# A change to a kernel

A Trainium2 kernel in Tile. Each change is traced through the code before it is run; then its result is given, and at the end why.

## The inputs

From the reference program:

~~~python
D_MODEL = 1024
BATCH = 1
SEQ = 256
DEPTH = 2
HEAD_DIM = 64
A_HEADS = 6
A_KV_HEADS = 2
A_GROUP = A_HEADS // A_KV_HEADS
A_WIDTH = A_HEADS * HEAD_DIM
A_KV_DIM = A_KV_HEADS * HEAD_DIM
WINDOW = 128
BLOCK = 128
SSM_WIDTH = D_MODEL // 4
SSM_GROUP_CH = 16
SSM_GROUPS = SSM_WIDTH // SSM_GROUP_CH
SSM_STATE = 64
DT_MIN = 1e-3
DT_MAX = 1e-1
MLA_HEADS = 6
MLA_NOPE = 64
MLA_ROPE = 32
MLA_V = 64
MLA_Q_RANK = 192
MLA_KV_RANK = 128
MLA_WIDTH = MLA_HEADS * MLA_V
ROPE_BASE = 10000.0
MIX_WIDTH = A_WIDTH + SSM_WIDTH + MLA_WIDTH
IN_SIZES = [A_WIDTH, A_KV_DIM, A_KV_DIM, SSM_WIDTH, MLA_Q_RANK, MLA_KV_RANK, MLA_ROPE]
IN_COLS = sum(IN_SIZES)
N_EXPERT_GROUPS = 4
EXPERTS_PER_GROUP = 8
TOP_K = 2
D_EXPERT = D_MODEL // 4
EPS = 1e-6
NEG_INF = -1e30
kernel_name = "hymba_style_hybrid_encoder"
~~~

The reference program's inputs, by name, type and shape:

~~~text
x: float32 [1, 256, 1024]
ln1_g: float32 [2, 1024]
w_in: float32 [2, 1024, 1248]
attn_sink: float32 [2, 6]
ssm_lam_re: float32 [2, 2, 16, 64]
ssm_lam_im: float32 [2, 2, 16, 64]
ssm_log_dt: float32 [2, 2, 16]
ssm_b_re: float32 [2, 2, 16, 64, 16]
ssm_b_im: float32 [2, 2, 16, 64, 16]
ssm_c_re: float32 [2, 2, 16, 16, 64]
ssm_c_im: float32 [2, 2, 16, 16, 64]
ssm_d: float32 [2, 256]
ssm_w_glu: float32 [2, 256, 512]
ssm_b_glu: float32 [2, 512]
mla_q_norm_g: float32 [2, 192]
mla_w_uq: float32 [2, 192, 576]
mla_kv_norm_g: float32 [2, 128]
mla_w_ukv: float32 [2, 128, 768]
out_g_attn: float32 [2, 384]
out_g_ssm: float32 [2, 256]
out_g_mla: float32 [2, 384]
w_out: float32 [2, 1024, 1024]
ln2_g: float32 [2, 1024]
w_router_group: float32 [2, 1024, 4]
b_router_group: float32 [2, 4]
w_router_expert: float32 [2, 1024, 32]
b_router_expert: float32 [2, 32]
w_gate: float32 [2, 4, 8, 1024, 256]
w_up: float32 [2, 4, 8, 1024, 256]
w_down: float32 [2, 4, 8, 256, 1024]
final_g: float32 [1024]
~~~

## The kernel

This version passes the check below. Parts that the changes do not touch are left out, as marked.

~~~python
import math
from contextlib import ExitStack
import numpy as np
import concourse.bass as bass
import concourse.tile as tile
from concourse import mybir
from concourse.bass import ds
from concourse._compat import with_exitstack
F32 = mybir.dt.float32
F32R = mybir.dt.float32r
BF = mybir.dt.bfloat16
I32 = mybir.dt.int32
U32 = mybir.dt.uint32
AF = mybir.ActivationFunctionType
OP = mybir.AluOpType
AX = mybir.AxisListType
L = 2
D = 1024
T = 256
NE = 32
CAP = 64
GE = 4
EPS = 1e-6
MAGIC = 12582912.0
INV2PI = 1.0 / (2.0 * math.pi)
PI_A = 6.28125
PI_B = 2.0 * math.pi - 6.28125
PI_LO = 3.1415925
MAXU = 8
NPAGE = 13
WORK = 8
C_ID, C_DIST, C_COS, C_SIN, C_IOTA, C_P, C_TRI, C_Q, C_E5, C_ID2 = 0, 128, 512, 544, 576, 704, 706, 834, 962, 972
C_N = 1004
V_LN1, V_LN2, V_GA, V_GS, V_GM, V_BG, V_QG, V_KG, V_SINK, V_RB, V_D = 0, 8, 16, 19, 21, 24, 28, 30, 31, 43, 83
V_N = 91
def constants():
# ... lines 37 to 43 left out
    for tt in range(2):
# ... lines 45 to 56 left out
def pack(a):
# ... lines 58 to 61 left out
    hp = np.concatenate([np.r_[c * 64:(c + 1) * 64, (3 + c) * 64:(4 + c) * 64] for c in range(3)])
    v = np.zeros((L, 128, V_N), np.float32)
    for l in range(L):
        def cols(vec):
            return vec.reshape(-1, 128).T
# ... lines 67 to 79 left out
        v[l, :, V_D:V_D + 8] = np.tile(a["ssm_d"][l].reshape(8, 32).T, (4, 1))
# ... lines 81 to 85 left out
    def kp(m):
        return m.reshape(L, 8, 128, -1).transpose(0, 2, 1, 3)
# ... lines 88 to 118 left out
def hybrid_encoder_kernel(ctx, tc, I, out, dbg=None):
    nc = tc.nc
    V, S, G, PE = nc.vector, nc.scalar, nc.gpsimd, nc.tensor
    cp = ctx.enter_context(tc.tile_pool(name="cp", bufs=1))
    ring = ctx.enter_context(tc.tile_pool(name="ring", bufs=NPAGE))
    psp = ctx.enter_context(tc.tile_pool(name="psp", bufs=8, space=bass.MemoryType.PSUM))
    def ps(name):
        return psp.tile([128, 512], F32, tag="ps", name=name)
# ... lines 127 to 148 left out
    st = {"next": 0, "live": 0, "tiles": {}, "layer": 0, "reserve": WORK}
    def pump():
        while st["next"] < len(chunks):
            key, parts = chunks[st["next"]]
            res = WORK if key[0] > st["layer"] else st["reserve"]
            if st["live"] + max(res, 0) >= NPAGE:
                break
            t = ring.tile([128, 2048], F32, tag="pg", name="pg")
            for shp, view, src in parts:
                n = int(np.prod(shp))
                tv = t[:, :n]
                if len(shp) == 2:
                    tv = tv.rearrange("p (a b) -> p a b", a=shp[0])
                else:
                    tv = tv.rearrange("p (a b c) -> p a b c", a=shp[0], b=shp[1])
                nc.sync.dma_start(view(tv), src)
            st["tiles"][key] = tv
            st["next"] += 1
            st["live"] += 1
    def page(*key):
        return st["tiles"][key]
    def done(*keys):
        for k in keys:
            del st["tiles"][k]
            st["live"] -= 1
        pump()
    def work_page(name):
        assert st["live"] < NPAGE, name
        st["live"] += 1
        st["reserve"] -= 1
        return ring.tile([128, 2048], F32, tag="pg", name=name)
    def work_done(n, reserve=None):
        st["live"] -= n
        if reserve is not None:
            st["reserve"] = reserve
        pump()
    x = cp.tile([128, 2, D], F32, name="x")
    for tt in range(2):
        nc.sync.dma_start(x[:, tt, :], I["x"][tt * 128:(tt + 1) * 128, :])
    cst = cp.tile([128, C_N], F32, name="cst")
    nc.sync.dma_start(cst, I["cst"])
    vec = cp.tile([128, L, V_N], F32, name="vec")
    nc.sync.dma_start(vec, I["vec"].rearrange("l p n -> p l n"))
    small = {}
    def load_sp(l):
        small["sp"] = cp.tile([128, 1072], F32, tag="sp", name="sp")
        nc.sync.dma_start(small["sp"], I["sp"][l])
    def load_small(l):
        for n, src, shape in (("uqa", I["w_uq"][l, :128, :], [128, 576]), ("uqb", I["w_uq"][l, 128:, :], [64, 576]),
                              ("ukv", I["w_ukv"][l], [128, 768]), ("glu", I["w_glu"][l], [128, 2, 512]),
                              ("wr", I["w_r"][l], [128, 8, 40])):
            small[n] = cp.tile(shape, F32, tag=n, name=n)
            nc.sync.dma_start(small[n], src)
    ident = cst[:, C_ID:C_ID + 128]
    iota = cst[:, C_IOTA:C_IOTA + 128]
    neghalf = cp.tile([128, 8], F32, name="neghalf")
    G.memset(neghalf, -0.5)
    ones = cp.tile([128, 128], F32, name="ones")
    G.memset(ones, 1.0)
    halfpi = cp.tile([128, 1], F32, name="halfpi")
    G.memset(halfpi, math.pi / 2)
    tri = cp.tile([128, 128], BF, name="tri")
    onesb = cp.tile([128, 128], BF, name="onesb")
    G.memset(onesb, 1.0)
    def rstd(dst, sums, inv_n):
        n = dst.shape[1]
        G.tensor_scalar(dst, sums, inv_n, EPS, op0=OP.mult, op1=OP.add)
        G.tensor_tensor(dst, dst, neghalf[:, :n], OP.pow)
    flip = [0]
    def copy(dst, src, scale=None):
        flip[0] ^= 1
        if flip[0]:
            if scale is None:
                S.copy(dst, src)
            else:
                S.activation(dst, src, AF.Copy, scale=scale)
        else:
            if scale is None:
                V.tensor_copy(dst, src)
            else:
                V.tensor_scalar(dst, src, scale, None, op0=OP.mult)
    def transpose(dst, src):
        PE.transpose(dst, src, ident[:src.shape[0], :src.shape[0]])
    def mixer(l):
        st["layer"], st["reserve"] = l, WORK
        with tc.tile_pool(name=f"mx{l}", bufs=1, reuse_waits="tile") as mp:
            vc = vec[:, l, :]
            def tl(shape, tag, name=None, dt=F32, bufs=1):
                return mp.tile(shape, dt, tag=tag, name=name or tag, bufs=bufs)
            def sm(name, shape=(16,)):
                return tl([128] + list(shape), name)
            def halves(t, shape):
                n = int(np.prod(shape))
                pat = {2: "p (a b) -> p a b", 3: "p (a b c) -> p a b c"}[len(shape)]
                kw = dict(a=shape[0]) if len(shape) == 2 else dict(a=shape[0], b=shape[1])
                return [t[:, 1024 * i:1024 * i + n].rearrange(pat, **kw) for i in range(2)]
# ... lines 245 to 249 left out
            rstd(r1, ssq, 1.0 / D)
            xT = tl([128, 8, T], "xT")
            for k in range(0, 8, 2):
                p = ps("xtp")
# ... lines 254 to 257 left out
                for j in range(2):
                    copy(xT[:, k + j, :], p[:, 256 * j:256 * j + 256], vc[:, V_LN1 + k + j:V_LN1 + k + j + 1])
            dg = tl([128, 2, 128], "dg")
            rbp = ps("rbp")
            for tt in range(2):
                G.tensor_scalar(dg[:, tt, :], ident, r1[:, tt:tt + 1], None, op0=OP.mult)
                PE.matmul(rbp[:, 128 * tt:128 * tt + 128], ones, dg[:, tt, :], start=True, stop=True)
            rb = tl([128, T], "rb")
            S.copy(rb, rbp[:, :T])
# ... lines 267 to 272 left out
            def reduce_angle(r, a, tmp):
                V.tensor_scalar(tmp, a, INV2PI, MAGIC, op0=OP.mult, op1=OP.add)
                V.tensor_scalar(tmp, tmp, MAGIC, None, op0=OP.subtract)
                V.scalar_tensor_tensor(r, tmp, -PI_A, a, op0=OP.mult, op1=OP.add)
                V.scalar_tensor_tensor(r, tmp, -PI_B, r, op0=OP.mult, op1=OP.add)
            def sincos(sn, cs, r, tmp):
                V.tensor_scalar(r, r, PI_LO, -PI_LO, op0=OP.min, op1=OP.max)
                V.scalar_tensor_tensor(tmp, r, -1.0, r, op0=OP.mult, op1=OP.max)
                S.activation(sn, r, AF.Sin)
                S.activation(cs, tmp, AF.Sin, scale=-1.0, bias=halfpi)
            def d4(t, n):
                return t.rearrange("p (d t o) -> p d t o", d=2, o=1).to_broadcast([128, 2, 8, n])
# ... lines 285 to 321 left out
            def b16(t):
                return t.unsqueeze(2).to_broadcast([128, 16, 16])
            bbr, bbi, bt = sm("bbr", (16, 16)), sm("bbi", (16, 16)), sm("bt", (16, 16))
            V.tensor_tensor(bbr, br, b16(fr), OP.mult)
            V.tensor_tensor(bt, bi, b16(fi), OP.mult)
            V.tensor_tensor(bbr, bbr, bt, OP.subtract)
            V.tensor_tensor(bbi, bi, b16(fr), OP.mult)
            V.tensor_tensor(bt, br, b16(fi), OP.mult)
            V.tensor_tensor(bbi, bbi, bt, OP.add)
            uT = tl([128, 2, T], "uT")
            wu = page(l, "u")
            for c in range(2):
# ... lines 334 to 336 left out
                V.tensor_tensor(uT[:, c, :], p[:, :T], rb, OP.mult)
            done((l, "u"))
            u4p = ps("u4p")
            for j in range(4):
                for i in range(8):
                    PE.matmul(u4p[32 * j:32 * j + 32, 64 * i:64 * i + 64], ident[:, 32 * (i % 4):32 * (i % 4) + 32],
                              uT[:, i // 4, :].rearrange("p (q j) -> p j q", j=4)[:, j, :],
                              start=True, stop=True, tile_position=(0, 32 * j))
            u4 = tl([128, 8, 64], "u4")
            S.copy(u4.rearrange("p i q -> p (i q)"), u4p)
            q2 = cst[:, C_Q:C_Q + 128].rearrange("p (d o q) -> p d o q", d=2, o=1).to_broadcast([128, 2, 8, 64])
# ... lines 348 to 353 left out
            def rot_tables():
                ta, tb = halves(pg_w, (16, 64))
                tcc, _ = halves(pg_v, (16, 64))
                V.tensor_tensor(ta.rearrange("p (d t) q -> p d t q", d=2), q2, d4(r4, 64), OP.mult)
                reduce_angle(tb, ta, tcc)
                sincos(rs, rc, tb, tcc)
                G.tensor_copy(dec, m4.unsqueeze(2).to_broadcast([128, 16, 64]))
                G.memset(dec[:, 0:8, 0:1], 0.0)
                G.memset(dec[:, 8:16, 63:64], 0.0)
# ... lines 363 to 370 left out
            def s5_ops(d):
                tsl = slice(8 * d, 8 * d + 8)
                sl = slice(3, None, -1) if d == 0 else slice(4, 0, -1)
                if d == 0:
                    G.memset(pg_g, 0.0)
                def pw(t, sl, n):
                    return t[:, tsl, sl].unsqueeze(3).to_broadcast([128, 8, n, 16])
                def bc(t, n):
                    return t[:, tsl, :].unsqueeze(2).to_broadcast([128, 8, n, 16])
                def cmul(dst, n, terms, op):
                    m1, m2 = halves(pg_w, (8, n, 16))
                    (a1, b1), (a2, b2) = terms
                    G.tensor_tensor(m1, a1, b1, OP.mult)
                    V.tensor_tensor(m2, a2, b2, OP.mult)
                    for hf in range(2):
                        p = slice(64 * hf, 64 * hf + 64)
                        V.tensor_tensor(dst[p, :, :, 16 * hf:16 * hf + 16], m1[p], m2[p], op)
# ... lines 388 to 422 left out
            def s5_scan(d, sps):
                tsl = slice(8 * d, 8 * d + 8)
                def fl(t):
                    return t[:, tsl, :].rearrange("p t q -> p (t q)")
                def rot(sr, si, outr, outi, neg):
                    ma, mb, mc, md = (pg_v[:, 512 * i:512 * i + 512] for i in range(4))
                    V.tensor_tensor(ma, sr, fl(rc), OP.mult)
                    V.tensor_tensor(mb, si, fl(rs), OP.mult)
                    V.tensor_tensor(outr, ma, mb, OP.add if neg else OP.subtract)
                    V.tensor_tensor(mc, si if neg else fl(zi), fl(rc), OP.mult)
                    V.tensor_tensor(md, sr, fl(rs), OP.mult)
                    V.tensor_tensor(outi, mc, md, OP.subtract if neg else OP.add)
# ... lines 435 to 449 left out
            def proj_nat():
                w0, w1 = page(l, "nat", 0), page(l, "nat", 1)
                for tt in range(2):
                    p = ps("natp")
                    for k in range(8):
                        PE.matmul(p[:, :480], xT[:, k, 128 * tt:128 * tt + 128], (w0 if k < 4 else w1)[:, k % 4, :],
                                  start=(k == 0), stop=(k == 7))
                    S.activation(va[:, tt, :], p[:, :128], AF.Copy, scale=r1[:, tt:tt + 1])
                    S.activation(nat[:, tt, :], p[:, 128:480], AF.Copy, scale=r1[:, tt:tt + 1])
                done((l, "nat", 0), (l, "nat", 1))
            qaT = tl([128, 3, T], "qaT")
            kaT = tl([128, T], "kaT")
            def proj_qk():
                for c in range(4):
                    wq = page(l, "qk", c // 2)
                    p = ps("qkp")
                    for k in range(8):
                        PE.matmul(p[:, :T], wq[:, k, 128 * (c % 2):128 * (c % 2) + 128], xT[:, k, :],
                                  start=(k == 0), stop=(k == 7))
                    V.tensor_tensor(qaT[:, c, :] if c < 3 else kaT, p[:, :T], rb, OP.mult)
                done((l, "qk", 0), (l, "qk", 1))
# ... lines 471 to 498 left out
            def finish(c, n, g, k, vg, src):
                V.tensor_scalar(hT[:, k, :], src, vc[:, vg + c:vg + c + 1], None, op0=OP.mult)
                if c == 0:
                    S.activation(sqs[g], src, AF.Square)
                else:
                    S.activation(sq[:, c - 1, :], src, AF.Square)
                    G.tensor_tensor(sqs[g], sqs[g], sq[:, c - 1, :], OP.add)
            def group_rstd(g, w):
                p = ps("sgp")
                for tt in range(2):
                    PE.matmul(p[:, tt:tt + 1], sqs[g][:, 128 * tt:128 * tt + 128], ones[:, 0:1], start=True, stop=True)
                V.tensor_copy(rg[:, g, :], p[:, 0:2])
                rstd(rg[:, g, :], rg[:, g, :], 1.0 / w)
# ... lines 512 to 633 left out
                yp = ps("yp")
# ... lines 635 to 675 left out
            def out_proj(g, k0, n):
                for tt in range(2):
                    for hf in range(2):
                        p = ps("op")
                        for k in range(n):
                            kk = k0 + k
                            PE.matmul(p, hT[:, kk, 128 * tt:128 * tt + 128],
                                      page(l, "o", kk // 2)[:, kk % 2, 512 * hf:512 * hf + 512],
                                      start=(k == 0), stop=(k == n - 1))
                        xs = x[:, tt, 512 * hf:512 * hf + 512]
                        V.scalar_tensor_tensor(xs, p, rg[:, g, tt:tt + 1], xs, op0=OP.mult, op1=OP.add)
            def twelve(a, b):
                return [(a if i < 8 else b)[:, 256 * (i % 8):256 * (i % 8) + 256] for i in range(12)]
# ... lines 689 to 699 left out
            PA = twelve(work_page("PA0"), work_page("PA1"))
# ... lines 701 to 709 left out
            PM = twelve(work_page("PM0"), work_page("PM1"))
# ... lines 711 to 725 left out
    def moe(l):
        with tc.tile_pool(name=f"moe{l}", bufs=1, reuse_waits="tile") as mo:
            vc = vec[:, l, :]
            xk = x.rearrange("p t (d k) -> p t k d", k=8)
            def mt(shape, name, dt=F32, tag=None, bufs=1):
                return mo.tile(shape, dt, tag=tag or name, name=name, bufs=bufs)
            ssq, r2 = mt([128, 2], "ssq2"), mt([128, 2], "r2")
            junk = mt([128, D], "jk", tag="yl", bufs=2)
            wr = mt([128, 8, 40], "wrg")
            V.tensor_tensor(wr, small["wr"], vc[:, V_LN2:V_LN2 + 8].unsqueeze(2).to_broadcast([128, 8, 40]), OP.mult)
            xT = mt([128, 8, T], "xT2", tag="xe", bufs=2)
            lg = mt([128, 2, 40], "lg")
            lp = ps("lp")
# ... lines 739 to 782 left out
            def onehot(g):
                P = mt([128, 2, GE, CAP], "oh", F32R, bufs=2)
                V.tensor_tensor(P, iota[:, 0:CAP].unsqueeze(1).unsqueeze(1).to_broadcast([128, 2, GE, CAP]),
                                rk[:, :, GE * g:GE * g + GE].unsqueeze(3).to_broadcast([128, 2, GE, CAP]), OP.is_equal)
                return P, mt([128, 8, GE, CAP], "xe", bufs=2), mt([128, 2, GE, CAP], "pgt", bufs=2)
            def weigh(g, P, pgt):
                G.tensor_tensor(pgt, P.bitcast(F32),
                                gate[:, :, GE * g:GE * g + GE].unsqueeze(3).to_broadcast([128, 2, GE, CAP]), OP.mult)
            def gather(P, xe, k):
                p = ps("gp")
                n = 0
                for tt in range(2):
                    for h in (xh, xl):
                        PE.matmul(p[:, :GE * CAP], h[:, tt, k, :], P[:, tt].rearrange("p e c -> p (e c)"),
                                  start=(n == 0), stop=(n == 3))
                        n += 1
                copy(xe[:, k].rearrange("p e c -> p (e c)"), p[:, :GE * CAP], vc[:, V_LN2 + k:V_LN2 + k + 1])
# ... lines 800 to 809 left out
            wt, dv = mt([128, 2, 2], "wt"), mt([128, 2], "dv")
            V.tensor_tensor(dv, e8[:, :, 1], e8[:, :, 0], OP.subtract)
            S.activation(dv, dv, AF.Exp)
            V.scalar_tensor_tensor(wt[:, :, 0], dv, 1.0, sg, op0=OP.add, op1=OP.mult)
            V.reciprocal(wt[:, :, 0], wt[:, :, 0])
            V.tensor_tensor(wt[:, :, 1], dv, wt[:, :, 0], OP.mult)
            V.tensor_tensor(mk, mk, wt.unsqueeze(3).to_broadcast([128, 2, 2, NE]), OP.mult)
            V.tensor_tensor(gate, mk[:, :, 0], mk[:, :, 1], OP.add)
            weigh(0, cur[0], cur[2])
            cn = ps("cn")
            PE.matmul(cn[0:1, 0:NE], onesb[:, 0:1], msk[:, 0, :], start=True, stop=False)
            PE.matmul(cn[0:1, 0:NE], onesb[:, 0:1], msk[:, 1, :], start=False, stop=True)
            fl, pos = mt([1, 2 * NE], "fl"), mt([1, 2 * NE], "pos")
            for j in range(2):
                V.tensor_scalar(fl[:, NE * j:NE * j + NE], cn[0:1, 0:NE], CAP + 128.0 * j + 0.5, None, op0=OP.is_gt)
            V.tensor_tensor_scan(pos, ones[0:1, :2 * NE], fl, 0.0, OP.mult, OP.add)
            un = mt([1, 2 * MAXU + 1], "un")
            V.tensor_copy(un[:, 2 * MAXU:], pos[:, 2 * NE - 1:])
            V.tensor_tensor(pos, pos, fl, OP.mult)
            V.tensor_scalar(pos, pos, 1.0, None, op0=OP.subtract)
            uo = mt([1, MAXU, 2 * NE], "uo", tag="yl", bufs=2)
            V.tensor_tensor(uo, iota[0:1, 0:MAXU].unsqueeze(2).to_broadcast([1, MAXU, 2 * NE]),
                            pos.unsqueeze(1).to_broadcast([1, MAXU, 2 * NE]), OP.is_equal)
            V.tensor_reduce(un[:, MAXU:2 * MAXU], uo[:, :, NE:], axis=AX.X, op=OP.add)
            uv = uo.rearrange("p u (j e) -> p u j e", j=2)
            V.tensor_tensor(uv, uv, iota[0:1, 0:NE].unsqueeze(1).unsqueeze(1).to_broadcast([1, MAXU, 2, NE]), OP.mult)
            V.tensor_reduce(un[:, 0:MAXU], uo, axis=AX.X, op=OP.add)
            V.tensor_scalar(un[:, MAXU:2 * MAXU], un[:, MAXU:2 * MAXU], 128.0, float(CAP), op0=OP.mult, op1=OP.add)
            ui = mt([1, 2 * MAXU + 1], "ui", I32)
            V.tensor_copy(ui, un)
            ubp = ps("ubp")
            PE.matmul(ubp[:, :2 * MAXU], ones[0:1, :], un[:, :2 * MAXU], start=True, stop=True)
            ub = mt([128, 2 * MAXU], "ub")
            V.tensor_copy(ub, ubp[:, :2 * MAXU])
            def combine(pend):
                Sm, yh, yl = pend
                for hf in range(2):
                    for tt in range(2):
                        p = ps("cp")
                        c = slice(512 * hf, 512 * hf + 512)
                        PE.matmul(p, Sm[:, 128 * tt:128 * tt + 128], yh[:, c], start=True, stop=False)
                        PE.matmul(p, Sm[:, 128 * tt:128 * tt + 128], yl[:, c], start=False, stop=True)
                        V.tensor_tensor(x[:, tt, c], p, x[:, tt, c], OP.add)
            pend = None
            NG, PG = NE // GE, GE // 2
            for pr in range(NE // 2):
                g, ip = pr // PG, pr % PG
                if ip == 0 and g + 1 < NG:
                    nxt = onehot(g + 1)
                    weigh(g + 1, nxt[0], nxt[2])
                xe, pgt = cur[1], cur[2]
                ea, eb = 2 * pr, 2 * pr + 1
                sp_ = ps("sp_")
                for tt in range(2):
                    transpose(sp_[:, 128 * tt:128 * tt + 128],
                              pgt[:, tt, 2 * ip:2 * ip + 2, :].rearrange("p e c -> p (e c)"))
                Sm = mt([128, T], "sm", F32R, bufs=3)
                gs, gj = mt([128, 1], "gs", bufs=3), mt([128, T], "gj")
                S.activation(gj, sp_[:, :T], AF.Copy, accum_out=gs)
                V.tensor_scalar(Sm, sp_[:, :T], 0.0, None, op0=OP.is_gt)
                gu = ps("gu")
                for k in range(8):
                    for s, e in ((0, ea), (1, eb)):
                        PE.matmul(gu[64 * s:64 * s + 64, :], xe[:, k, e % GE, :],
                                  page(l, "gu", e, k // 4)[:, k % 4].rearrange("p a f -> p (a f)"),
                                  start=(k == 0), stop=(k == 7), tile_position=(0, 64 * s))
                done(*[(l, "gu", e, h) for e in (ea, eb) for h in range(2)])
                sl, hh = mt([128, 256], "sl", bufs=2), mt([128, 256], "hh", bufs=2)
                S.activation(sl, gu[:, 0:256], AF.Silu)
                V.scalar_tensor_tensor(hh, gu[:, 256:512], gs, sl, op0=OP.mult, op1=OP.mult)
                if g + 1 < NG:
                    for k in range(8 // PG * ip, 8 // PG * (ip + 1)):
                        gather(nxt[0], nxt[1], k)
                hp = ps("hp")
                for j in range(2):
                    transpose(hp[:, 128 * j:128 * j + 128], hh.rearrange("p (f j) -> p j f", j=2)[:, j, :])
                hT = mt([128, 2, 128], "ht", bufs=2)
                copy(hT.rearrange("p a b -> p (a b)"), hp[:, :256])
                if pend is not None:
                    combine(pend)
                yh, yl = mt([128, D], "yh", F32R, bufs=2), mt([128, D], "yl", F32R, bufs=2)
                for hf in range(2):
                    yp = ps("yp2")
                    for j in range(2):
                        for s, e in ((0, ea), (1, eb)):
                            PE.matmul(yp[64 * s:64 * s + 64, :], hT[:, j, 64 * s:64 * s + 64],
                                      page(l, "dn", e)[:, j, 512 * hf:512 * hf + 512],
                                      start=(j == 0), stop=(j == 1), tile_position=(0, 64 * s))
                    c = slice(512 * hf, 512 * hf + 512)
                    S.copy(yh[:, c], yp)
                    V.tensor_tensor(yl[:, c], yp, yh[:, c].bitcast(F32), OP.subtract)
                done((l, "dn", ea), (l, "dn", eb))
                pend = (Sm, yh, yl)
                if ip == PG - 1 and g + 1 < NG:
                    cur = nxt
                if pr == 3 and l + 1 < L:
                    load_sp(l + 1)
            combine(pend)
            nu = nc.values_load(ui[0:1, 2 * MAXU:], min_val=0, max_val=MAXU - 1)
            with tc.For_i(0, nu, 1) as it:
                e = nc.sync.value_load(ui[0:1, ds(it, 1)], min_val=0, max_val=NE - 1)
                wgu = [ring.tile([128, 2048], F32, tag="pg", name=f"wgu{h}").rearrange("p (k a f) -> p k a f", k=4, a=2)
                       for h in range(2)]
                wdn = ring.tile([128, 2048], F32, tag="pg", name="wdn").rearrange("p (j d) -> p j d", j=2)
                for h in range(2):
                    for a, n in enumerate(("w_gate", "w_up")):
                        nc.sync.dma_start(wgu[h][:, :, a, :], I[n][l][ds(e, 1)].rearrange(
                            "a (p k) f -> p (a k) f", k=8)[:, 4 * h:4 * h + 4, :])
                nc.sync.dma_start(wdn, I["w_down"][l][ds(e, 1)].rearrange("a (p j) d -> p (a j) d", j=2))
                eb = mt([128, 2], "ebc")
                V.tensor_copy(eb[:, 0:1], ub[:, ds(it, 1)])
                V.tensor_copy(eb[:, 1:2], ub[:, ds(it + MAXU, 1)])
                oh, rs_, jk = mt([128, NE], "ohu"), mt([128, 4], "rsu"), mt([128, NE], "jku")
                V.tensor_scalar(oh, io32, eb[:, 0:1], None, op0=OP.is_equal)
                for tt in range(2):
                    V.tensor_tensor_reduce(jk, rk[:, tt, :], oh, 1.0, 0.0, OP.mult, OP.add, rs_[:, tt:tt + 1])
                    V.tensor_tensor_reduce(jk, gate[:, tt, :], oh, 1.0, 0.0, OP.mult, OP.add, rs_[:, 2 + tt:3 + tt])
                V.tensor_scalar(rs_[:, 0:2], rs_[:, 0:2], eb[:, 1:2], None, op0=OP.subtract)
                Pu, Pg = mt([128, 2, 128], "Pu", F32R, tag="sm", bufs=3), mt([128, 2, 128], "Pg", tag="gj")
                for tt in range(2):
                    V.tensor_scalar(Pu[:, tt], iota, rs_[:, tt:tt + 1], None, op0=OP.is_equal)
                    V.tensor_scalar(Pg[:, tt], iota, rs_[:, tt:tt + 1], rs_[:, 2 + tt:3 + tt], op0=OP.is_equal,
                                    op1=OP.mult)
                xu = mt([128, 8, 128], "xu", tag="xe", bufs=2)
                for k in range(8):
                    p = ps("gpu")
                    n = 0
                    for tt in range(2):
                        for h in (xh, xl):
                            PE.matmul(p[:, :128], h[:, tt, k, :], Pu[:, tt], start=(n == 0), stop=(n == 3))
                            n += 1
                    copy(xu[:, k], p[:, :128], vc[:, V_LN2 + k:V_LN2 + k + 1])
                sp_ = ps("spu")
                for tt in range(2):
                    transpose(sp_[:, 128 * tt:128 * tt + 128], Pg[:, tt])
                su = mt([128, T], "su", tag="hh", bufs=2)
                V.tensor_copy(su, sp_[:, :T])
                gu = ps("guu")
                for k in range(8):
                    PE.matmul(gu, xu[:, k], wgu[k // 4][:, k % 4].rearrange("p a f -> p (a f)"), start=(k == 0),
                              stop=(k == 7))
                sl, hh = mt([128, 256], "slu", tag="sl", bufs=2), mt([128, 256], "hhu", tag="hh", bufs=2)
                S.activation(sl, gu[:, 0:256], AF.Silu)
                V.tensor_tensor(hh, gu[:, 256:512], sl, OP.mult)
                hp = ps("hpu")
                for j in range(2):
                    transpose(hp[:, 128 * j:128 * j + 128], hh.rearrange("p (f j) -> p j f", j=2)[:, j, :])
                hT = mt([128, 2, 128], "htu", tag="ht", bufs=2)
                copy(hT.rearrange("p a b -> p (a b)"), hp[:, :256])
                yu = mt([128, D], "yu", tag="yl", bufs=2)
                for hf in range(2):
                    c = slice(512 * hf, 512 * hf + 512)
                    yp = ps("ypu")
                    for j in range(2):
                        PE.matmul(yp, hT[:, j, :], wdn[:, j, c], start=(j == 0), stop=(j == 1))
                    copy(yu[:, c], yp)
                    for tt in range(2):
                        p = ps("cpu")
                        PE.matmul(p, su[:, 128 * tt:128 * tt + 128], yu[:, c], start=True, stop=True)
                        V.tensor_tensor(x[:, tt, c], p, x[:, tt, c], OP.add)
# ... lines 970 to 982 left out
    with tc.tile_pool(name="fin", bufs=1) as fp:
# ... lines 984 to 987 left out
        fg = fp.tile([128, D], F32, name="fg")
        nc.sync.dma_start(fg, I["final_g"].to_broadcast([128, D]))
        ssq = fp.tile([128, 2], F32, name="ssqf")
        junk = fp.tile([128, D], F32, name="junkf")
        rf = fp.tile([128, 2], F32, name="rf")
        for tt in range(2):
            S.activation(junk, x[:, tt, :], AF.Square, accum_out=ssq[:, tt:tt + 1])
        rstd(rf, ssq, 1.0 / D)
        y = fp.tile([128, 2, D], F32, name="y")
        for tt in range(2):
            V.scalar_tensor_tensor(y[:, tt, :], x[:, tt, :], rf[:, tt:tt + 1], fg, op0=OP.mult, op1=OP.mult)
            nc.sync.dma_start(out[tt * 128:(tt + 1) * 128, :], y[:, tt, :])
_INS = ["x", "cst", "vec", "w_u", "w_qk", "w_nat", "w_o", "w_uq", "w_ukv", "w_glu", "w_r", "sp",
        "w_gate", "w_up", "w_down", "final_g"]
def kernel(**inputs):
# ... lines 1003 to 1007 left out
    for name in _INS:
        a = packed[name]
        arrays[f"in_{name}_dram"] = a
        args[name] = nc.dram_tensor(f"in_{name}_dram", a.shape, mybir.dt.from_np(a.dtype), kind="ExternalInput").ap()
    o = nc.dram_tensor("out_0_dram", (T, D), F32, kind="ExternalOutput").ap()
# ... lines 1013 to 1017 left out
~~~

## The check

Each version is built for the chip and then run in the instruction-level simulator with its race detector on. The run must end, and the outputs must be finite and agree with the reference within bounds. A version can fail by a data race, a semaphore race, a deadlock, NaN or inf, wrong values, a read of memory that it has not written, or a refusal by the build. The simulator fills memory that was never written with NaN and refuses most reads of bytes that still belong to an earlier tile. Tile gives a tile its slot at its first write; tiles of one tag take their slots in the order in which the code first writes them, while other ready work may be reordered; a deadlock over slots is found when the kernel is built.

## Change 1, to the kernel above

~~~diff
--- before.py
+++ after.py
@@ -20,13 +20,14 @@
 NE = 32
 CAP = 64
 GE = 4
+UNIT_LOAD, UNIT_AT = 8, 11
 EPS = 1e-6
 MAGIC = 12582912.0
 INV2PI = 1.0 / (2.0 * math.pi)
 PI_A = 6.28125
 PI_B = 2.0 * math.pi - 6.28125
 PI_LO = 3.1415925
-MAXU = 8
+MAXU = 7
 NPAGE = 13
 WORK = 8
 C_ID, C_DIST, C_COS, C_SIN, C_IOTA, C_P, C_TRI, C_Q, C_E5, C_ID2 = 0, 128, 512, 544, 576, 704, 706, 834, 962, 972
@@ -257,13 +258,6 @@
                                   x[:, tt, 128 * (k + j):128 * (k + j) + 128])
                 for j in range(2):
                     copy(xT[:, k + j, :], p[:, 256 * j:256 * j + 256], vc[:, V_LN1 + k + j:V_LN1 + k + j + 1])
-            dg = tl([128, 2, 128], "dg")
-            rbp = ps("rbp")
-            for tt in range(2):
-                G.tensor_scalar(dg[:, tt, :], ident, r1[:, tt:tt + 1], None, op0=OP.mult)
-                PE.matmul(rbp[:, 128 * tt:128 * tt + 128], ones, dg[:, tt, :], start=True, stop=True)
-            rb = tl([128, T], "rb")
-            S.copy(rb, rbp[:, :T])
             sp = small["sp"]
             lr, li, ld = sp[:, 0:16], sp[:, 16:32], sp[:, 32:48]
             br = sp[:, 48:304].rearrange("p (t c) -> p t c", c=16)
@@ -330,11 +324,21 @@
             V.tensor_tensor(bbi, bbi, bt, OP.add)
             uT = tl([128, 2, T], "uT")
             wu = page(l, "u")
+            ups = []
             for c in range(2):
                 p = ps("up")
                 for k in range(8):
                     PE.matmul(p[:, :T], wu[:, k, 128 * c:128 * c + 128], xT[:, k, :], start=(k == 0), stop=(k == 7))
-                V.tensor_tensor(uT[:, c, :], p[:, :T], rb, OP.mult)
+                ups.append(p)
+            dg = tl([128, 2, 128], "dg")
+            rbp = ps("rbp")
+            for tt in range(2):
+                G.tensor_scalar(dg[:, tt, :], ident, r1[:, tt:tt + 1], None, op0=OP.mult)
+                PE.matmul(rbp[:, 128 * tt:128 * tt + 128], ones, dg[:, tt, :], start=True, stop=True)
+            rb = tl([128, T], "rb")
+            S.copy(rb, rbp[:, :T])
+            for c in range(2):
+                V.tensor_tensor(uT[:, c, :], ups[c][:, :T], rb, OP.mult)
             done((l, "u"))
             u4p = ps("u4p")
             for j in range(4):
@@ -726,6 +730,7 @@
     def moe(l):
         with tc.tile_pool(name=f"moe{l}", bufs=1, reuse_waits="tile") as mo:
             vc = vec[:, l, :]
+            st["reserve"] = 3
             xk = x.rearrange("p t (d k) -> p t k d", k=8)
             def mt(shape, name, dt=F32, tag=None, bufs=1):
                 return mo.tile(shape, dt, tag=tag or name, name=name, bufs=bufs)
@@ -816,31 +821,6 @@
             V.tensor_tensor(mk, mk, wt.unsqueeze(3).to_broadcast([128, 2, 2, NE]), OP.mult)
             V.tensor_tensor(gate, mk[:, :, 0], mk[:, :, 1], OP.add)
             weigh(0, cur[0], cur[2])
-            cn = ps("cn")
-            PE.matmul(cn[0:1, 0:NE], onesb[:, 0:1], msk[:, 0, :], start=True, stop=False)
-            PE.matmul(cn[0:1, 0:NE], onesb[:, 0:1], msk[:, 1, :], start=False, stop=True)
-            fl, pos = mt([1, 2 * NE], "fl"), mt([1, 2 * NE], "pos")
-            for j in range(2):
-                V.tensor_scalar(fl[:, NE * j:NE * j + NE], cn[0:1, 0:NE], CAP + 128.0 * j + 0.5, None, op0=OP.is_gt)
-            V.tensor_tensor_scan(pos, ones[0:1, :2 * NE], fl, 0.0, OP.mult, OP.add)
-            un = mt([1, 2 * MAXU + 1], "un")
-            V.tensor_copy(un[:, 2 * MAXU:], pos[:, 2 * NE - 1:])
-            V.tensor_tensor(pos, pos, fl, OP.mult)
-            V.tensor_scalar(pos, pos, 1.0, None, op0=OP.subtract)
-            uo = mt([1, MAXU, 2 * NE], "uo", tag="yl", bufs=2)
-            V.tensor_tensor(uo, iota[0:1, 0:MAXU].unsqueeze(2).to_broadcast([1, MAXU, 2 * NE]),
-                            pos.unsqueeze(1).to_broadcast([1, MAXU, 2 * NE]), OP.is_equal)
-            V.tensor_reduce(un[:, MAXU:2 * MAXU], uo[:, :, NE:], axis=AX.X, op=OP.add)
-            uv = uo.rearrange("p u (j e) -> p u j e", j=2)
-            V.tensor_tensor(uv, uv, iota[0:1, 0:NE].unsqueeze(1).unsqueeze(1).to_broadcast([1, MAXU, 2, NE]), OP.mult)
-            V.tensor_reduce(un[:, 0:MAXU], uo, axis=AX.X, op=OP.add)
-            V.tensor_scalar(un[:, MAXU:2 * MAXU], un[:, MAXU:2 * MAXU], 128.0, float(CAP), op0=OP.mult, op1=OP.add)
-            ui = mt([1, 2 * MAXU + 1], "ui", I32)
-            V.tensor_copy(ui, un)
-            ubp = ps("ubp")
-            PE.matmul(ubp[:, :2 * MAXU], ones[0:1, :], un[:, :2 * MAXU], start=True, stop=True)
-            ub = mt([128, 2 * MAXU], "ub")
-            V.tensor_copy(ub, ubp[:, :2 * MAXU])
             def combine(pend):
                 Sm, yh, yl = pend
                 for hf in range(2):
@@ -850,6 +830,122 @@
                         PE.matmul(p, Sm[:, 128 * tt:128 * tt + 128], yh[:, c], start=True, stop=False)
                         PE.matmul(p, Sm[:, 128 * tt:128 * tt + 128], yl[:, c], start=False, stop=True)
                         V.tensor_tensor(x[:, tt, c], p, x[:, tt, c], OP.add)
+            def unit_list():
+                cn = ps("cn")
+                PE.matmul(cn[0:1, 0:NE], onesb[:, 0:1], msk[:, 0, :], start=True, stop=False)
+                PE.matmul(cn[0:1, 0:NE], onesb[:, 0:1], msk[:, 1, :], start=False, stop=True)
+                fl, pos = mt([1, 2 * NE], "fl"), mt([1, 2 * NE], "pos")
+                for j in range(2):
+                    V.tensor_scalar(fl[:, NE * j:NE * j + NE], cn[0:1, 0:NE], CAP + 128.0 * j + 0.5, None, op0=OP.is_gt)
+                V.tensor_tensor_scan(pos, ones[0:1, :2 * NE], fl, 0.0, OP.mult, OP.add)
+                un = mt([1, 2 * MAXU + 1], "un")
+                V.tensor_copy(un[:, 2 * MAXU:], pos[:, 2 * NE - 1:])
+                V.tensor_tensor(pos, pos, fl, OP.mult)
+                V.tensor_scalar(pos, pos, 1.0, None, op0=OP.subtract)
+                uo = mt([1, MAXU, 2 * NE], "uo", tag="yl", bufs=2)
+                V.tensor_tensor(uo, iota[0:1, 0:MAXU].unsqueeze(2).to_broadcast([1, MAXU, 2 * NE]),
+                                pos.unsqueeze(1).to_broadcast([1, MAXU, 2 * NE]), OP.is_equal)
+                V.tensor_reduce(un[:, MAXU:2 * MAXU], uo[:, :, NE:], axis=AX.X, op=OP.add)
+                uv = uo.rearrange("p u (j e) -> p u j e", j=2)
+                V.tensor_tensor(uv, uv, iota[0:1, 0:NE].unsqueeze(1).unsqueeze(1).to_broadcast([1, MAXU, 2, NE]), OP.mult)
+                V.tensor_reduce(un[:, 0:MAXU], uo, axis=AX.X, op=OP.add)
+                V.tensor_scalar(un[:, MAXU:2 * MAXU], un[:, MAXU:2 * MAXU], 128.0, float(CAP), op0=OP.mult, op1=OP.add)
+                ui = mt([1, 2 * MAXU + 1], "ui", I32)
+                V.tensor_copy(ui, un)
+                ubp = ps("ubp")
+                PE.matmul(ubp[:, :2 * MAXU], ones[0:1, :], un[:, :2 * MAXU], start=True, stop=True)
+                ub = mt([128, 2 * MAXU], "ub")
+                V.tensor_copy(ub, ubp[:, :2 * MAXU])
+                return ui, ub
+            def slots(blocks):
+                p = ps("slp")
+                for tt in range(2):
+                    transpose(p[:, 128 * tt:128 * tt + 128], blocks[tt])
+                Sm = mt([128, T], "sm", F32R, bufs=3)
+                gs, gj = mt([128, 1], "gs", bufs=3), mt([128, T], "gj")
+                S.activation(gj, p[:, :T], AF.Copy, accum_out=gs)
+                V.tensor_scalar(Sm, p[:, :T], 0.0, None, op0=OP.is_gt)
+                return Sm, gs
+            def hidden(gu, gs):
+                sl, hh = mt([128, 256], "sl", bufs=2), mt([128, 256], "hh", bufs=2)
+                S.activation(sl, gu[:, 0:256], AF.Silu)
+                V.scalar_tensor_tensor(hh, gu[:, 256:512], gs, sl, op0=OP.mult, op1=OP.mult)
+                return hh
+            def hidden_t(hh):
+                hp = ps("hp")
+                for j in range(2):
+                    transpose(hp[:, 128 * j:128 * j + 128], hh.rearrange("p (f j) -> p j f", j=2)[:, j, :])
+                hT = mt([128, 2, 128], "ht", bufs=2)
+                copy(hT.rearrange("p a b -> p (a b)"), hp[:, :256])
+                return hT
+            def split_y(yp, yh, yl, c):
+                S.copy(yh[:, c], yp)
+                V.tensor_tensor(yl[:, c], yp, yh[:, c].bitcast(F32), OP.subtract)
+            uw = {}
+            def unit_load(u, **kw):
+                e = nc.sync.value_load(uw["ui"][0:1, u:u + 1], min_val=0, max_val=NE - 1)
+                for h in range(2):
+                    for a, n in enumerate(("w_gate", "w_up")):
+                        nc.sync.dma_start(uw["gu"][h][:, :, a, :], I[n][l][ds(e, 1)].rearrange(
+                            "a (p k) f -> p (a k) f", k=8)[:, 4 * h:4 * h + 4, :], **kw)
+                nc.sync.dma_start(uw["dn"], I["w_down"][l][ds(e, 1)].rearrange("a (p j) d -> p (a j) d", j=2), **kw)
+            def unit_prepare():
+                uw["gu"] = [work_page(f"wgu{h}").rearrange("p (k a f) -> p k a f", k=4, a=2) for h in range(2)]
+                uw["dn"] = work_page("wdn").rearrange("p (j d) -> p j d", j=2)
+                n = nc.sync.value_load(uw["ui"][0:1, 2 * MAXU:], min_val=0, max_val=MAXU)
+                unit_load(0, cond=n > 0, cond_hint=False)
+            def unit(u):
+                ub = uw["ub"]
+                oh, rs_, jk = mt([128, NE], "ohu"), mt([128, 4], "rsu"), mt([128, NE], "jku")
+                V.tensor_scalar(oh, io32, ub[:, u:u + 1], None, op0=OP.is_equal)
+                for tt in range(2):
+                    V.tensor_tensor_reduce(jk, rk[:, tt, :], oh, 1.0, 0.0, OP.mult, OP.add, rs_[:, tt:tt + 1])
+                    V.tensor_tensor_reduce(jk, gate[:, tt, :], oh, 1.0, 0.0, OP.mult, OP.add, rs_[:, 2 + tt:3 + tt])
+                V.tensor_scalar(rs_[:, 0:2], rs_[:, 0:2], ub[:, MAXU + u:MAXU + u + 1], None, op0=OP.subtract)
+                Pu, Pg = mt([128, 2, 128], "Pu", F32R), mt([128, 2, 128], "Pg", tag="hh", bufs=2)
+                for tt in range(2):
+                    V.tensor_scalar(Pu[:, tt], iota, rs_[:, tt:tt + 1], None, op0=OP.is_equal)
+                    V.tensor_scalar(Pg[:, tt], iota, rs_[:, tt:tt + 1], rs_[:, 2 + tt:3 + tt], op0=OP.is_equal,
+                                    op1=OP.mult)
+                xu = mt([128, D], "xu", tag="yl", bufs=2)
+                for hf in range(2):
+                    p = ps("gpu")
+                    n = 0
+                    for tt in range(2):
+                        for h in (xh, xl):
+                            PE.matmul(p, Pu[:, tt], h[:, tt, 4 * hf:4 * hf + 4, :].rearrange("p k d -> p (k d)"),
+                                      start=(n == 0), stop=(n == 3))
+                            n += 1
+                    copy(xu[:, 512 * hf:512 * hf + 512], p)
+                xuT = mt([128, 8, 128], "xuT", tag="yh", bufs=2)
+                for hf in range(2):
+                    p = ps("xup")
+                    for k in range(4):
+                        transpose(p[:, 128 * k:128 * k + 128], xu[:, 128 * (4 * hf + k):128 * (4 * hf + k) + 128])
+                    V.tensor_tensor(xuT[:, 4 * hf:4 * hf + 4, :], p.rearrange("p (k s) -> p k s", k=4),
+                                    vc[:, V_LN2 + 4 * hf:V_LN2 + 4 * hf + 4].unsqueeze(2).to_broadcast([128, 4, 128]),
+                                    OP.mult)
+                Sm, gs = slots([Pg[:, 0], Pg[:, 1]])
+                gu = ps("guu")
+                for k in range(8):
+                    PE.matmul(gu, xuT[:, k], uw["gu"][k // 4][:, k % 4].rearrange("p a f -> p (a f)"),
+                              start=(k == 0), stop=(k == 7))
+                hT = hidden_t(hidden(gu, gs))
+                yh, yl = mt([128, D], "yh", F32R, bufs=2), mt([128, D], "yl", F32R, bufs=2)
+                for hf in range(2):
+                    c = slice(512 * hf, 512 * hf + 512)
+                    yp = ps("ypu")
+                    for j in range(2):
+                        PE.matmul(yp, hT[:, j, :], uw["dn"][:, j, c], start=(j == 0), stop=(j == 1))
+                    split_y(yp, yh, yl, c)
+                combine((Sm, yh, yl))
+            def unit_chain(nu, u):
+                with tc.If(nu > u):
+                    if u:
+                        unit_load(u)
+                    unit(u)
+                    if u + 1 < MAXU:
+                        unit_chain(nu, u + 1)
             pend = None
             NG, PG = NE // GE, GE // 2
             for pr in range(NE // 2):
@@ -859,14 +955,7 @@
                     weigh(g + 1, nxt[0], nxt[2])
                 xe, pgt = cur[1], cur[2]
                 ea, eb = 2 * pr, 2 * pr + 1
-                sp_ = ps("sp_")
-                for tt in range(2):
-                    transpose(sp_[:, 128 * tt:128 * tt + 128],
-                              pgt[:, tt, 2 * ip:2 * ip + 2, :].rearrange("p e c -> p (e c)"))
-                Sm = mt([128, T], "sm", F32R, bufs=3)
-                gs, gj = mt([128, 1], "gs", bufs=3), mt([128, T], "gj")
-                S.activation(gj, sp_[:, :T], AF.Copy, accum_out=gs)
-                V.tensor_scalar(Sm, sp_[:, :T], 0.0, None, op0=OP.is_gt)
+                Sm, gs = slots([pgt[:, tt, 2 * ip:2 * ip + 2, :].rearrange("p e c -> p (e c)") for tt in range(2)])
                 gu = ps("gu")
                 for k in range(8):
                     for s, e in ((0, ea), (1, eb)):
@@ -874,17 +963,11 @@
                                   page(l, "gu", e, k // 4)[:, k % 4].rearrange("p a f -> p (a f)"),
                                   start=(k == 0), stop=(k == 7), tile_position=(0, 64 * s))
                 done(*[(l, "gu", e, h) for e in (ea, eb) for h in range(2)])
-                sl, hh = mt([128, 256], "sl", bufs=2), mt([128, 256], "hh", bufs=2)
-                S.activation(sl, gu[:, 0:256], AF.Silu)
-                V.scalar_tensor_tensor(hh, gu[:, 256:512], gs, sl, op0=OP.mult, op1=OP.mult)
+                hh = hidden(gu, gs)
                 if g + 1 < NG:
                     for k in range(8 // PG * ip, 8 // PG * (ip + 1)):
                         gather(nxt[0], nxt[1], k)
-                hp = ps("hp")
-                for j in range(2):
-                    transpose(hp[:, 128 * j:128 * j + 128], hh.rearrange("p (f j) -> p j f", j=2)[:, j, :])
-                hT = mt([128, 2, 128], "ht", bufs=2)
-                copy(hT.rearrange("p a b -> p (a b)"), hp[:, :256])
+                hT = hidden_t(hh)
                 if pend is not None:
                     combine(pend)
                 yh, yl = mt([128, D], "yh", F32R, bufs=2), mt([128, D], "yl", F32R, bufs=2)
@@ -896,77 +979,21 @@
                                       page(l, "dn", e)[:, j, 512 * hf:512 * hf + 512],
                                       start=(j == 0), stop=(j == 1), tile_position=(0, 64 * s))
                     c = slice(512 * hf, 512 * hf + 512)
-                    S.copy(yh[:, c], yp)
-                    V.tensor_tensor(yl[:, c], yp, yh[:, c].bitcast(F32), OP.subtract)
+                    split_y(yp, yh, yl, c)
                 done((l, "dn", ea), (l, "dn", eb))
                 pend = (Sm, yh, yl)
                 if ip == PG - 1 and g + 1 < NG:
                     cur = nxt
                 if pr == 3 and l + 1 < L:
                     load_sp(l + 1)
+                if pr == 1:
+                    uw["ui"], uw["ub"] = unit_list()
+                if pr == UNIT_LOAD:
+                    unit_prepare()
+                if pr == UNIT_AT:
+                    unit_chain(nc.values_load(uw["ui"][0:1, 2 * MAXU:], min_val=0, max_val=MAXU), 0)
+                    work_done(3, 0)
             combine(pend)
-            nu = nc.values_load(ui[0:1, 2 * MAXU:], min_val=0, max_val=MAXU - 1)
-            with tc.For_i(0, nu, 1) as it:
-                e = nc.sync.value_load(ui[0:1, ds(it, 1)], min_val=0, max_val=NE - 1)
-                wgu = [ring.tile([128, 2048], F32, tag="pg", name=f"wgu{h}").rearrange("p (k a f) -> p k a f", k=4, a=2)
-                       for h in range(2)]
-                wdn = ring.tile([128, 2048], F32, tag="pg", name="wdn").rearrange("p (j d) -> p j d", j=2)
-                for h in range(2):
-                    for a, n in enumerate(("w_gate", "w_up")):
-                        nc.sync.dma_start(wgu[h][:, :, a, :], I[n][l][ds(e, 1)].rearrange(
-                            "a (p k) f -> p (a k) f", k=8)[:, 4 * h:4 * h + 4, :])
-                nc.sync.dma_start(wdn, I["w_down"][l][ds(e, 1)].rearrange("a (p j) d -> p (a j) d", j=2))
-                eb = mt([128, 2], "ebc")
-                V.tensor_copy(eb[:, 0:1], ub[:, ds(it, 1)])
-                V.tensor_copy(eb[:, 1:2], ub[:, ds(it + MAXU, 1)])
-                oh, rs_, jk = mt([128, NE], "ohu"), mt([128, 4], "rsu"), mt([128, NE], "jku")
-                V.tensor_scalar(oh, io32, eb[:, 0:1], None, op0=OP.is_equal)
-                for tt in range(2):
-                    V.tensor_tensor_reduce(jk, rk[:, tt, :], oh, 1.0, 0.0, OP.mult, OP.add, rs_[:, tt:tt + 1])
-                    V.tensor_tensor_reduce(jk, gate[:, tt, :], oh, 1.0, 0.0, OP.mult, OP.add, rs_[:, 2 + tt:3 + tt])
-                V.tensor_scalar(rs_[:, 0:2], rs_[:, 0:2], eb[:, 1:2], None, op0=OP.subtract)
-                Pu, Pg = mt([128, 2, 128], "Pu", F32R, tag="sm", bufs=3), mt([128, 2, 128], "Pg", tag="gj")
-                for tt in range(2):
-                    V.tensor_scalar(Pu[:, tt], iota, rs_[:, tt:tt + 1], None, op0=OP.is_equal)
-                    V.tensor_scalar(Pg[:, tt], iota, rs_[:, tt:tt + 1], rs_[:, 2 + tt:3 + tt], op0=OP.is_equal,
-                                    op1=OP.mult)
-                xu = mt([128, 8, 128], "xu", tag="xe", bufs=2)
-                for k in range(8):
-                    p = ps("gpu")
-                    n = 0
-                    for tt in range(2):
-                        for h in (xh, xl):
-                            PE.matmul(p[:, :128], h[:, tt, k, :], Pu[:, tt], start=(n == 0), stop=(n == 3))
-                            n += 1
-                    copy(xu[:, k], p[:, :128], vc[:, V_LN2 + k:V_LN2 + k + 1])
-                sp_ = ps("spu")
-                for tt in range(2):
-                    transpose(sp_[:, 128 * tt:128 * tt + 128], Pg[:, tt])
-                su = mt([128, T], "su", tag="hh", bufs=2)
-                V.tensor_copy(su, sp_[:, :T])
-                gu = ps("guu")
-                for k in range(8):
-                    PE.matmul(gu, xu[:, k], wgu[k // 4][:, k % 4].rearrange("p a f -> p (a f)"), start=(k == 0),
-                              stop=(k == 7))
-                sl, hh = mt([128, 256], "slu", tag="sl", bufs=2), mt([128, 256], "hhu", tag="hh", bufs=2)
-                S.activation(sl, gu[:, 0:256], AF.Silu)
-                V.tensor_tensor(hh, gu[:, 256:512], sl, OP.mult)
-                hp = ps("hpu")
-                for j in range(2):
-                    transpose(hp[:, 128 * j:128 * j + 128], hh.rearrange("p (f j) -> p j f", j=2)[:, j, :])
-                hT = mt([128, 2, 128], "htu", tag="ht", bufs=2)
-                copy(hT.rearrange("p a b -> p (a b)"), hp[:, :256])
-                yu = mt([128, D], "yu", tag="yl", bufs=2)
-                for hf in range(2):
-                    c = slice(512 * hf, 512 * hf + 512)
-                    yp = ps("ypu")
-                    for j in range(2):
-                        PE.matmul(yp, hT[:, j, :], wdn[:, j, c], start=(j == 0), stop=(j == 1))
-                    copy(yu[:, c], yp)
-                    for tt in range(2):
-                        p = ps("cpu")
-                        PE.matmul(p, su[:, 128 * tt:128 * tt + 128], yu[:, c], start=True, stop=True)
-                        V.tensor_tensor(x[:, tt, c], p, x[:, tt, c], OP.add)
     pump()
     load_sp(0)
     load_small(0)
~~~

### Trace

1. Hunks in order.
- Constants: `UNIT_LOAD, UNIT_AT = 8, 11`; `MAXU` goes from 8 to 7.
- Mixer: the `dg`, `rbp`, `rb` block moves below the two `up` matmul groups, whose banks stay open in `ups`.
- `moe`: `st["reserve"] = 3`.
- The overflow list moves into `unit_list`, called at `pr == 1` (tags `fl`, `pos`, `un`, `yl`, `ui`, `ub`, two PSUM tiles).
- `slots`, `hidden`, `hidden_t`, `split_y` wrap existing lines.
- `unit_load`, `unit_prepare`, `unit`, `unit_chain` are new: three ring pages, tags `Pu`, `hh`, `yl`, `yh`, `sm`, `gs`, `gj`, `sl`, `ht`.
- The `For_i` block goes; nested `tc.If` at `pr == 11` replaces it.

2. Does 7 cover every overflow unit? There are 256 tokens times 2 choices, so 512 assignments. `fl` flags counts above 64.5 and above 192.5. One flag costs at least 65 assignments and 7·65 = 455 fits, while 8·65 = 520 does not. Two flags on one expert cost 193, more than 130. The maximum is 7, the old load's upper bound too (`MAXU - 1`). `ui` has 15 entries and the count sits at 14. `uo` is 7·64 = 448 floats in a `yl` slot of 1024.

3. Mixer: is `rb` read before its new place? The printed lines between, the angle helpers and the `bbr`/`bbi` products among them, do not use it. Part of that stretch is left out and is not guessed at. The first printed read is `uT[:, c, :]`, after `S.copy(rb, rbp[:, :T])`. PSUM use is `up`, `up`, `rbp`: three of eight slots. The Pool op reads `ident` and `r1` from SBUF only. `done((l, "u"))` still follows the matmuls that read the page.

4. Page counts. Could `assert st["live"] < NPAGE` fire? `pump` stops when live + 3 >= 13, so it loads no further than live 10. If the mixer left 13 live, at pr 0 `done` of four gives 9, pump to 10; `done` of two gives 8, pump to 10. At pr 8 live is at most 10; `work_page` sees 10, 11, 12, leaving 13 and reserve 0. With ten pages resident, each pair's six are present at its start if the chunk order follows the experts; that order is left out. At pr 9 `done` of four gives 9 and pump refills to 13. `work_done(3, 0)` subtracts the same three. Next-layer keys still use `WORK` = 8, so they stop at live 5, and `mixer` resets the reserve. The accounting balances.

5. Who writes `wgu` and `wdn` before the first read? `unit_load(0, cond=n > 0, cond_hint=False)` writes all of them: h = 0,1 and a = 0,1 cover both halves of each page, plus `wdn`. The reader `unit(0)` is under `tc.If(nu > 0)`, with `n` and `nu` loaded from the same `ui` word. For count 0 neither happens. For count 3: unit 0 reads the early load, then nested blocks run `unit_load(1)` and `unit_load(2)` unconditionally before their units. Their overwrite of the pages is a write after read that Tile orders against the `guu` and `ypu` matmuls. How the skipped DMA settles its semaphore is builder behaviour that the Trainium skill does not state.

6. Tag `yh`, two slots, at pr 11. `pend` holds pr 11's `yh`, read only in pr 12. Pr 10's was released by `combine(pend)` earlier in pr 11. In the unit `xuT` takes the free slot; its last readers are the eight `guu` matmuls. Then `yh` takes that slot, written after them through `hT`. Could it wait on `pend`? No, since slots come from the free ones. Unit 1's `xuT` follows unit 0's `combine`, which frees `yh`. Tag `yl` goes alike: `xu` is finished after the eight transposes, then `yl`. No cycle appears.

7. Other tags. `hh` (2): `Pg` is 256 floats, read by the transposes in `slots`, before `hh` needs anything of it. `sm` (3): `pend` plus one per unit. `gj` (1): written by one activation. At pr 1, `uo` needs a `yl` slot: pr 1's is in `pend`, pr 0's was freed by pr 1's `combine`. It is done before pr 2's `yl`, or takes the slot in turn. `msk` is now read at pr 1; its allocation is left out, so its tag cannot be judged, but no printed loop tile names it.

8. Unit arithmetic. `PE.matmul(p, Pu[:, tt], h[:, tt, 4*hf:4*hf+4, :])` gives [slot, k·128+d], 512 columns, exactly one bank, four matmuls with one start. The two operands only swapped roles. The Trainium skill's matmul page gives `lhsT.T @ rhs`, hence rows of tokens by slot. Each transpose of 128 columns gives d on partitions, and `vc[:, V_LN2 + 4*hf + k]` scales by d, matching the old per-k `copy` scale. Weights use `"a (p k) f -> p (a k) f"`, the same k split, so `guu` contracts consistently.

9. Gate weighting. `slots` sums each row of transposed `Pg`, giving the slot's gate in `gs`, and `Sm` is 0/1. `hidden` multiplies by `gs`, so the product equals the old gate in `su`. Empty slots have `gs` = 0 and zero rows of `Sm`. `yh` plus `yl` restores the value across the rounding.

10. Operand legality. `xuT`'s product reads PSUM and SBUF; the Trainium skill on PSUM allows one PSUM tensor input for VectorE. `split_y` and `hidden` also have one each. The loads and scalars `ub[:, u:u+1]` are SBUF. No added Pool op touches PSUM.

11. Accumulation into `x`: the unit's `combine` adds before pr 12's. Both read-modify-write through VectorE on tracked tiles, and addition order only moves rounding. `xh`, `xl`, `rk`, `gate` are still live, being read later by gathers and weighing. Unit bytes: `Pu` adds 1 KiB per partition against the removed `ebc`; the total cannot be formed.

12. Forecast: nothing printed leads to a failure. The riskiest new access is the read of `uw["gu"]` in `unit(0)` after a conditional DMA; `with tc.If(nu > u)` over the same count closes it. Remaining doubt lies in the builder's handling of nested Ifs and conditional loads, and in `msk`'s unseen tag. A pass is the likelier outcome.

Verdict before the run: it passes the check (chance of passing: 77 in 100).

### Result

The version deadlocked.

~~~text
DeadlockException: Deadlock detected!
Tile xu_2796 (needed by I-2780, BassTileConditionalBlock from kernel.py::943) is waiting for a slot of tag 'yl' of pool 'moe0' (bufs=2); only 1 of that tag's slots is held (by yl_2745), but this control-flow block can't start until as many are free as its body uses.
Tile pg_3536 (needed by I-3537, InstDMACopy from kernel.py::165) is waiting for a slot of tag 'pg' (without tag= or offset=, a tile's tag is its name) of pool 'ring' (bufs=13); all of that tag's slots are held by pg_2583, pg_2586, pg_2654, pg_2657, pg_2685, pg_2687, pg_2689, pg_2692, pg_2760, pg_2763, wdn_2419, wgu0_2417, wgu1_2418.
If the tiles on a line above must be live at the same time, raise bufs= for their tag or give some of them another tag.
  line 1040, in kernel: with tile.TileContext(nc) as tc:
~~~

## Trying a fix

The first line says that the block cannot start until as many `yl` slots are free as its body uses, with `yl_2745` holding one of 2. Each `unit` takes two, for `xu` and its own `yl`. At pr 11 `pend` still holds that pair's `yl`, and its only reader is the `combine(pend)` of pr 12, which later blocks in code order cannot supply. The line setting it off is the `unit_chain` call placed between the two. Step 6 counted tiles one by one, not for the whole block. `yh` has the same slip: `xuT` and `yh` need two, `pend` holds one. `sm` may too. The `pg` line follows: all 13 are held, three of them until the block ends. A repair can empty `pend` before the block; combining there frees all three tags without more bytes.

~~~diff
--- before.py
+++ after.py
@@ -992,4 +992,6 @@
                     unit_prepare()
                 if pr == UNIT_AT:
+                    combine(pend)
+                    pend = None
                     unit_chain(nc.values_load(uw["ui"][0:1, 2 * MAXU:], min_val=0, max_val=MAXU), 0)
                     work_done(3, 0)
~~~

After `combine(pend)` no live tile of `yl`, `yh` or `sm` remains, so the block finds its slots, and each nested block follows its parent's `combine`. With `pend = None`, pr 12 skips its combine, so the pair is added to `x` once, only earlier. No tile is added. What remains is what the deadlock may have hidden: registers over seven nested Ifs, and the conditional loads of `wgu` and `wdn`. A pass is likelier than not. Chance of passing: 75 in 100.

The patched version passed the check.

The pass bears out the cause and shows that nothing else hid behind the deadlock in this check; the patched version was not run on a chip. How many overflow units the check's inputs make run is not printed. The patch cures the fault. It gives up the deferral of pr 11's `combine` past pr 12's `gu` matmuls. Placing the chain in pr 12, after its `combine(pend)` and before the new `yh` and `yl`, was not tried: there pr 12's own `Sm` and `hT` would be held across the block and count against `sm` and `ht`. Whether `yh` or `sm` alone would have blocked was not tested.

## Why change 1 failed

When all tiles of a tag that a Tile control-flow block uses are first written in it, the block starts only when that tag has as many free slots as the whole body uses; the message says this of `yl`. A tile of such a tag whose last reader is written after the block and cannot run before it, as here the `combine(pend)` of pr 12, therefore counts against the body from outside. Before the change the overflow loop stood behind the final `combine(pend)`, where no `pend` was live, and its body took a single tile of that tag, `yu`.

On a chip. The build stops while the instructions are being ordered, so no program exists and nothing reaches a chip.

The trace in hindsight. Step 6 went wrong. It noted that "`pend` holds pr 11's `yh`, read only in pr 12", then let the unit take "the free slot", and closed with "Tag `yl` goes alike" and "No cycle appears". It treated tiles inside `tc.If` as taking slots one at a time at first write, as in straight code. A Tile `If` is scheduled as a discrete unit, with nothing inside interleaved with what is outside, so no combine of pr 12 can run part way through it.

No step compared the place of the removed `For_i` block, or its use of the tag, with the new ones.

Step 4's page accounting balances, but it assumed that the three work pages come free, which needs the block to run. Step 12 repeated step 6's error and named the read after the conditional DMA as the riskiest access; the patched version passed with that read unchanged.

To carry over. When code is put into a Tile control-flow block, count for each tag the slots that the whole body uses and add the tiles first written before the block that the body does not use and whose last reader is written after it and cannot run before it; the sum must fit in `bufs`.
